# A change to a kernel

A Trainium2 kernel in Tile for eight cores. Each change is traced through the code before it is run; then its result is given, and at the end why.

## The reference

~~~python
import jax, jax.numpy as jnp
from jax import lax
import numpy as np
D_MODEL = 2048
BATCH = 1
SEQ = 512
DEPTH = 1
PLE_DIM = 256
MIX_WIDTH = D_MODEL
HG_KEY = 128
HG_VAL = 128
HG_WIDTH = MIX_WIDTH // 2
HG_HEADS = HG_WIDTH // HG_KEY
ATT_HEAD_DIM = 128
ATT_WIDTH = MIX_WIDTH - HG_WIDTH
ATT_HEADS = ATT_WIDTH // ATT_HEAD_DIM
DILATED_BRANCHES = ((128, 1), (512, 4), (2048, 16))
ATT_BLOCK = 128
CHUNK = 64
D_FF = 5632
CONV_WIDTH = 3
EPS = 1e-6
IN_SIZES = (HG_WIDTH, HG_WIDTH, HG_WIDTH, HG_WIDTH, ATT_WIDTH, ATT_WIDTH, ATT_WIDTH)
IN_COLS = sum(IN_SIZES)
kernel_name = 'hymba_style_hgrn2_dilated_attn_trunk'
def rms_norm(x, w):
    x32 = x.astype(jnp.float32)
    y = x32 * lax.rsqrt(jnp.mean(x32 * x32, axis=-1, keepdims=True) + EPS)
    return (y * w.astype(jnp.float32)).astype(x.dtype)
def hgrn2_mixer(q_raw, f_raw, i_raw, g_raw, lb, norm_w):
    B, S, _ = q_raw.shape
    f32 = jnp.float32
    q = jax.nn.silu(q_raw.astype(f32)).reshape(B, S, HG_HEADS, HG_KEY)
    lbh = lb.astype(f32).reshape(HG_HEADS, HG_KEY)
    f = lbh + (1.0 - lbh) * jax.nn.sigmoid(f_raw.astype(f32).reshape(B, S, HG_HEADS, HG_KEY))
    k = 1.0 - f
    logf = jnp.log(f)
    v = i_raw.astype(f32).reshape(B, S, HG_HEADS, HG_VAL)
    n_chunks = S // CHUNK
    def to_chunks(t):
        return t.reshape(B, n_chunks, CHUNK, HG_HEADS, t.shape[-1]).transpose(1, 0, 3, 2, 4)
    qc, kc, vc = to_chunks(q), to_chunks(k), to_chunks(v)
    bc = jnp.cumsum(to_chunks(logf), axis=3)
    causal = jnp.tril(jnp.ones((CHUNK, CHUNK), dtype=bool))
    def step(state, xs):
        qt, kt, vt, bt = xs
        inter = jnp.einsum('bhck,bhkv->bhcv', qt * jnp.exp(bt), state)
        rel = bt[:, :, :, None, :] - bt[:, :, None, :, :]
        decay = jnp.exp(jnp.where(causal[:, :, None], rel, -jnp.inf))
        scores = jnp.einsum('bhtk,bhsk,bhtsk->bhts', qt, kt, decay)
        intra = jnp.einsum('bhts,bhsv->bhtv', scores, vt)
        b_last = bt[:, :, -1, :]
        new_state = jnp.exp(b_last)[..., None] * state + jnp.einsum(
            'bhsk,bhsv->bhkv', kt * jnp.exp(b_last[:, :, None, :] - bt), vt)
        return new_state, inter + intra
    s0 = jnp.zeros((B, HG_HEADS, HG_KEY, HG_VAL), f32)
    _, oc = lax.scan(step, s0, (qc, kc, vc, bc))
    o = oc.transpose(1, 0, 3, 2, 4).reshape(B, S, HG_HEADS, HG_VAL)
    o = o * lax.rsqrt(jnp.mean(o * o, axis=-1, keepdims=True) + EPS)
    o = o.reshape(B, S, HG_WIDTH) * norm_w.astype(f32) * jax.nn.silu(g_raw.astype(f32))
    return o.astype(q_raw.dtype)
def dilated_branch(q, k, v, window, dilation):
    B, Sp, H, E = q.shape
    span = window // dilation
    nb = Sp // dilation // ATT_BLOCK
    def to_blocks(t):
        return t.reshape(B, nb, ATT_BLOCK, dilation, H, E).transpose(0, 3, 4, 1, 2, 5)
    def with_prev(t):
        prev = jnp.pad(t[:, :, :, :-1], ((0, 0), (0, 0), (0, 0), (1, 0), (0, 0), (0, 0)))
        return jnp.concatenate([prev, t], axis=4)
    qb = to_blocks(q)
    kw, vw = with_prev(to_blocks(k)), with_prev(to_blocks(v))
    s = jnp.einsum('brhnqe,brhnke->brhnqk', qb, kw) * (E ** -0.5)
    qi = jnp.arange(ATT_BLOCK)[:, None]
    kj = jnp.arange(2 * ATT_BLOCK)[None, :]
    dist = ATT_BLOCK + qi - kj
    blk = jnp.arange(nb)[:, None, None]
    valid = (dist >= 0) & (dist <= span) & ((blk > 0) | (kj >= ATT_BLOCK)[None])
    s = jnp.where(valid, s, -jnp.inf)
    lse = jax.nn.logsumexp(s, axis=-1)
    o = jnp.einsum('brhnqk,brhnke->brhnqe', jnp.exp(s - lse[..., None]), vw)
    o = o.transpose(0, 3, 4, 1, 2, 5).reshape(B, Sp, H, E)
    lse = lse.transpose(0, 3, 4, 1, 2).reshape(B, Sp, H)
    return o, lse
def dilated_attention_mixer(q_raw, k_raw, v_raw):
    B, S, _ = q_raw.shape
    unit = ATT_BLOCK * max(d for _, d in DILATED_BRANCHES)
    Sp = -(-S // unit) * unit
    def prep(t):
        t = t.astype(jnp.float32).reshape(B, S, ATT_HEADS, ATT_HEAD_DIM)
        return jnp.pad(t, ((0, 0), (0, Sp - S), (0, 0), (0, 0)))
    q, k, v = prep(q_raw), prep(k_raw), prep(v_raw)
    branches = [dilated_branch(q, k, v, w, d) for w, d in DILATED_BRANCHES]
    outs = jnp.stack([o for o, _ in branches])
    lses = jnp.stack([l for _, l in branches])
    wts = jax.nn.softmax(lses, axis=0)
    o = jnp.einsum('nbsh,nbshe->bshe', wts, outs)[:, :S]
    return o.reshape(B, S, ATT_WIDTH).astype(q_raw.dtype)
def conv_gated_mlp(u, w_up, conv_w, conv_b, w_down):
    S = u.shape[1]
    up = u @ w_up
    pad = jnp.pad(up, ((0, 0), (CONV_WIDTH - 1, 0), (0, 0)))
    up = conv_b + sum(pad[:, j:j + S] * conv_w[j] for j in range(CONV_WIDTH))
    gate, val = jnp.split(up, 2, axis=-1)
    return (jax.nn.gelu(gate, approximate=True) * val) @ w_down
def setup_float32(seed: int = 0) -> dict:
    key = jax.random.key(0)
    ks = jax.random.split(key, 20)
    f32 = jnp.float32
    def nrm(k, shape, scale):
        return jax.random.normal(k, shape, f32) * scale
    def gain(k, shape):
        return 1.0 + 0.05 * jax.random.normal(k, shape, f32)
    L = DEPTH
    return {
        'x': nrm(ks[0], (BATCH, SEQ, D_MODEL), 1.0),
        'p': nrm(ks[1], (DEPTH, BATCH, SEQ, PLE_DIM), 1.0),
        'ln_mix_pre': gain(ks[2], (L, D_MODEL)),
        'w_in': nrm(ks[3], (L, D_MODEL, IN_COLS), D_MODEL ** -0.5),
        'lb_logits': nrm(ks[4], (L, HG_WIDTH), 0.1),
        'hgrn_norm': gain(ks[5], (L, HG_WIDTH)),
        'w_out': nrm(ks[6], (L, MIX_WIDTH, D_MODEL), MIX_WIDTH ** -0.5),
        'ln_mix_post': gain(ks[7], (L, D_MODEL)),
        'ln_ffn_pre': gain(ks[8], (L, D_MODEL)),
        'w_up': nrm(ks[9], (L, D_MODEL, 2 * D_FF), D_MODEL ** -0.5),
        'conv_w': nrm(ks[10], (L, CONV_WIDTH, 2 * D_FF), CONV_WIDTH ** -0.5),
        'conv_b': nrm(ks[11], (L, 2 * D_FF), 0.02),
        'w_down': nrm(ks[12], (L, D_FF, D_MODEL), D_FF ** -0.5),
        'ln_ffn_post': gain(ks[13], (L, D_MODEL)),
        'w_pe': nrm(ks[14], (L, PLE_DIM, D_MODEL), PLE_DIM ** -0.5),
        'w_pg': nrm(ks[15], (L, D_MODEL, D_MODEL), D_MODEL ** -0.5),
    }
def reference_float32(x, p, ln_mix_pre, w_in, lb_logits, hgrn_norm, w_out, ln_mix_post,
              ln_ffn_pre, w_up, conv_w, conv_b, w_down, ln_ffn_post, w_pe, w_pg):
    lb_all = jnp.cumsum(jax.nn.softmax(lb_logits.astype(jnp.float32), axis=0), axis=0)
    lb_all = lb_all - lb_all[0]
    split_at = [int(c) for c in np.cumsum(IN_SIZES)[:-1]]
    h = x
    for l in range(DEPTH):
        u = rms_norm(h, ln_mix_pre[l])
        hq, hf, hi, hg, aq, ak, av = jnp.split(u @ w_in[l], split_at, axis=-1)
        o_rec = hgrn2_mixer(hq, hf, hi, hg, lb_all[l], hgrn_norm[l])
        o_att = dilated_attention_mixer(aq, ak, av)
        mixed = jnp.concatenate([o_rec, o_att], axis=-1) @ w_out[l]
        h = h + rms_norm(mixed, ln_mix_post[l])
        y = conv_gated_mlp(rms_norm(h, ln_ffn_pre[l]), w_up[l], conv_w[l], conv_b[l], w_down[l])
        h = h + rms_norm(y, ln_ffn_post[l])
        h = h + (p[l] @ w_pe[l]) * jax.nn.sigmoid(h @ w_pg[l])
    return h
_drawn_inputs = setup_float32
def setup_float32(seed=0):
    import zlib
    import numpy as np
    out = dict(_drawn_inputs(seed))
    spreads = {}
    factors = {'conv_b': 3.571}
    for name, (base, spread) in spreads.items():
        noise = np.random.default_rng([zlib.crc32(name.encode()), seed]).standard_normal(out[name].shape)
        drawn = base * np.exp(spread * noise) if base else spread * noise
        out[name] = __import__('jax').numpy.asarray(drawn.astype(out[name].dtype))
    for name, factor in factors.items():
        out[name] = (out[name] * factor).astype(out[name].dtype)
    return out
def setup_inputs():
    return {k: jnp.asarray(v).astype(jnp.bfloat16) for k, v in setup_float32(0).items()}
def reference(**inputs):
    out = reference_float32(**{k: v.astype(jnp.float32) for k, v in inputs.items()})
    return jax.tree.map(lambda v: v.astype(jnp.bfloat16), out)
~~~

## The kernel

This version passes the check below. Parts that the changes do not touch are left out, as marked.

~~~python
import math
import numpy as np
import ml_dtypes
import concourse.bass as bass
import concourse.tile as tile
from concourse import mybir
BF = mybir.dt.bfloat16
F32 = mybir.dt.float32
AF = mybir.ActivationFunctionType
OP = mybir.AluOpType
AX = mybir.AxisListType
GROUPS = [list(range(8))]
EPS = 1e-6
D = 2048
S = 512
# ... lines 16 to 21 left out
def _constants():
    bf = ml_dtypes.bfloat16
    p = np.arange(128)
    ident = np.eye(128, dtype=np.float32)
# ... lines 26 to 44 left out
    return ident.astype(bf), cb.astype(bf), np.concatenate([hi, lo], axis=1), bd
def kernel(tc, ins, outs):
# ... lines 47 to 50 left out
    cb_d = nc.inline_tensor(cb_np, name="hk_const_bf")
    ab_d = nc.inline_tensor(ab_np, name="hk_abias")
    bd_d = nc.inline_tensor(bd_np.astype(np.float32), name="hk_bd")
    NCB = cb_np.shape[1]
    pid = nc.sync.partition_id()
    V, A, P, T, SY = nc.vector, nc.scalar, nc.gpsimd, nc.tensor, nc.sync
    def gate(dma, on):
        tc.add_manual_dep(dma.ins, on.ins.name,
                          mybir.DependencyInfo(mybir.DependencyClass.Sync, mybir.DependencyReason.DATA),
                          reason="bulk load kept out of an exchange")
    with (
        tc.tile_pool(name="keep", bufs=1) as kp,
        tc.tile_pool(name="psum", bufs=8, space=bass.MemoryType.PSUM) as pp,
    ):
        def psum(shape, dt=F32):
            return pp.tile(shape, dt, name="ps", tag="ps")
        identt = kp.tile([128, 128], BF, name="identt")
        cst = kp.tile([128, NCB], BF, name="cst")
        abias_t = kp.tile([128, 1024], BF, name="abias")
        bd_t = kp.tile([128, 128], F32, name="bd")
        onesf_t = kp.tile([128, 128], F32, name="onesf")
        ident = identt[:, :]
        hmask = cst[:, 0:384]
        sel = cst[:, 384:448].rearrange("p (j c) -> p j c", j=2)
        ones_bf = cst[:, 448:576]
        abias = abias_t[:, :]
        bd = bd_t[:, :]
        onesf = onesf_t[:, :]
        epsc = kp.tile([128, 1], F32, name="epsc")
        mhalf = kp.tile([128, 1], F32, name="mhalf")
        V.memset(epsc[:], EPS)
        V.memset(mhalf[:], -0.5)
        V.memset(onesf[:], 1.0)
        wz = onesf_t[:].bitcast(BF)
        CA, CB = 384, FC - 384
        wupA = kp.tile([128, 16, 2 * CA], BF, name="wupA")
        wupB = kp.tile([128, 16, 2 * CB], BF, name="wupB")
        par = kp.tile([128, 44], F32, name="par")
        lnp = kp.tile([128, 3, 512], BF, name="lnp")
        xs = kp.tile([128, 2, 512], BF, name="xs")
        oT = kp.tile([128, 2, 2, 2, 128], BF, name="oT")
        rvt = [[kp.tile([128, D], BF, name=f"rv{h}{j}") for j in range(2)] for h in range(2)]
        Ut = [kp.tile([128, 8, 512], BF, name=f"U{h}") for h in range(2)]
        woutb = kp.tile([128, 2, D], BF, name="woutb")
        xsum = [kp.tile([128, 1], F32, name=f"xsum{h}") for h in range(2)]
        ybuf = [kp.tile([128, D], BF, name=f"y{i}") for i in range(2)]
        p1_cm = tc.tile_pool(name="p1", bufs=1)
        p1 = p1_cm.__enter__()
        r1 = p1.tile([16, 128], BF, name="r1")
# ... lines 100 to 129 stand in the diff
        SY.dma_start(out=abias_t[:], in_=ab_d[:, :])
        for k in range(2):
            SY.dma_start(out=woutb[:, k, :], in_=ins["w_out"][0, bass.ds(pid * 128 + k * 1024, 128), :])
        SY.dma_start(out=bd_t[:], in_=bd_d[:, :])
        wupr = ins["w_up"][0].rearrange("(k p) n -> p k n", p=128)
        def load_wup(ks, part, gv):
            t, c0, cw = (wupA, 0, CA) if part == 0 else (wupB, CA, CB)
            return SY.dma_start(out=t[:, ks:ks + 8, gv * cw:(gv + 1) * cw],
                                in_=wupr[:, ks:ks + 8, bass.ds(pid * FC + gv * DFF + c0, cw)])
        lns = ("ln_mix_post", "ln_ffn_pre", "ln_ffn_post")
        small = []
        for h in range(2):
            small.append((xs[:, h, :], ins["x"][0, bass.ds(pid * 32 + h * 256, 32), :].rearrange("t (c f) -> c t f", c=4)))
        for i, nm in enumerate(lns):
            small.append((lnp[:, i, :], ins[nm][0].rearrange("(c f) -> c f", c=4).unsqueeze(1).to_broadcast([4, 32, 512])))
        for gv in range(2):
            off = pid * FC + gv * DFF
            small.append((r2[gv * 15:gv * 15 + 15, :],
                          ins["conv_w"][0, :, bass.ds(off, 640)].rearrange("q (n p) -> q n p", p=128)))
            small.append((r2[30 + gv * 5:35 + gv * 5, :], ins["conv_b"][0, bass.ds(off, 640)].rearrange("(n p) -> n p", p=128)))
            small.append((r2[40:43, gv * 64:gv * 64 + 64], ins["conv_w"][0, :, bass.ds(off + 640, 64)]))
            small.append((r2[43:44, gv * 64:gv * 64 + 64], ins["conv_b"][0:1, bass.ds(off + 640, 64)]))
        small.reverse()
        def load_small(n):
            for _ in range(min(n, len(small))):
                o, i = small.pop()
                SY.dma_start(out=o, in_=i)
        load_small(99)
        load_wup(0, 0, 0)
        lw = p1.tile([128, 17], F32, name="lw")
# ... lines 160 to 241 stand in the diff
        p1 = p1b_cm.__enter__()
        p1c_cm = tc.tile_pool(name="p1c", bufs=1, side="right")
        pf = p1c_cm.__enter__()
        def f32t(nm, tag=None, bufs=1):
            return pf.tile([128, S], F32, name=nm, tag=tag or nm, bufs=bufs)
        def bft(nm, pool=None):
            return (pool or p1).tile([128, S], BF, name=nm)
        smask = bft("smask", pf)
        P.memset(smask[:], 1.0)
        P.memset(smask[:].rearrange("p (c t) -> p c t", t=128)[:, :, 0:1], 0.0)
# ... lines 252 to 261 stand in the diff
            A.activation(tmp, x, AF.Abs)
            A.activation(tmp, tmp, AF.Exp, scale=-1.0)
            A.activation(tmp, tmp, AF.Ln, bias=1.0)
        def ls_dve(dst, x, tmp):
            V.scalar_tensor_tensor(out=dst, in0=x, scalar=0.0, in1=tmp, op0=OP.min, op1=OP.subtract)
        V.tensor_mul(fx[:], accf[:], rbc[:])
        ls_act(fx[:], tmpa[:])
        logf = tmpa
        ls_dve(logf[:], fx[:], tmpa[:])
        V.tensor_mul(qx[:], accq[:], rbc[:])
        ls_act(qx[:], tmpq[:])
        V.tensor_tensor_scan(bcum[:], smask[:], logf[:], 0.0, op0=OP.mult, op1=OP.add)
        V.tensor_sub(fx[:], logf[:], fx[:])
        A.activation(kb[:], fx[:], AF.Exp)
# ... lines 276 to 285 stand in the diff
                A.mul(vt[:, c, slot, :], ps[:, c, :], rstd[:, c:c + 1])
        pi = proj_tm_mm(2, range(4))
        accg = psum([128, S])
        proj_fm_k(accg, 4, KA, 0, 256)
        def level(l):
            m = LEVELS[l]
            dd = pf.tile([128, S], F32, name="dd", tag="dd", bufs=3)
            ee = pf.tile([128, S], BF, name="ee", tag="ee", bufs=3)
            n = S // (2 * m)
            bv = bcum[:].rearrange("p (n u) -> p n u", u=2 * m)
            dv = dd[:].rearrange("p (n u) -> p n u", u=2 * m)
            ev = ee[:].rearrange("p (n u) -> p n u", u=2 * m)
            ref = bv[:, :, m - 1:m].to_broadcast([128, n, m])
            eng = V if l in (1, 3, 6) else P
            eng.tensor_tensor(dv[:, :, 0:m], ref, bv[:, :, 0:m], op=OP.subtract)
            eng.tensor_tensor(dv[:, :, m:], bv[:, :, m:], ref, op=OP.subtract)
            A.activation(ee[:], dd[:], AF.Exp)
# ... lines 303 to 311 left out
        A.activation(tmpq[:], tmpq[:], AF.Exp)
# ... lines 313 to 320 left out
        V.tensor_tensor(vt[:, :, 0, :], pi[:], rstd[:].unsqueeze(2).to_broadcast([128, 4, 128]), op=OP.mult)
# ... lines 322 to 332 left out
        gx = p1.tile([128, S], F32, name="gx"); sg = p1.tile([128, S], F32, name="sg"); gm = p1.tile([128, 256], F32, name="gm")
        H0, H1 = slice(0, 256), slice(256, 512)
        V.tensor_mul(gx[:, H0], accg[:, H0], rbc[:, H0])
        l5[0]()
        l5[1]()
        dl = pf.tile([128, S], F32, name="dl", tag="dd", bufs=3)
        P.tensor_tensor(dl[:].rearrange("p (c t) -> p c t", t=128),
                        b3[:, :, 127:128].to_broadcast([128, 4, 128]), b3, op=OP.subtract)
        eb = pf.tile([128, S], BF, name="eb", tag="ee", bufs=3)
        A.activation(eb[:], bcum[:], AF.Exp)
        el = pf.tile([128, S], BF, name="el", tag="ee", bufs=3)
        A.activation(el[:], dl[:], AF.Exp)
        elast = p1.tile([128, 4], F32, name="elast")
        A.activation(elast[:], b3[:, :, 127], AF.Exp)
        qe = bft("qe")
        kh = bft("kh")
        def inter_factors():
            P.tensor_tensor(qe[:], qb[:], eb[:], op=OP.mult)
            V.tensor_mul(kh[:], kb[:], el[:])
        def gate1_pre():
            P.tensor_scalar(gm[:], gx[:, 256:512], 0.0, None, op0=OP.min)
            P.tensor_scalar(gx[:, 256:512], gx[:, 256:512], lw[:, 16:17], None, op0=OP.mult)
        def gate1_mid():
            P.tensor_tensor(gm[:], gm[:], sg[:, 256:512], op=OP.subtract)
            A.activation(sg[:, 256:512], gm[:], AF.Exp)
        def gate1_end():
            P.tensor_tensor(sg[:, 256:512], sg[:, 256:512], gx[:, 256:512], op=OP.mult)
        def g_gate2(h):
            sl = slice(h * 256, h * 256 + 256)
            V.scalar_tensor_tensor(out=sg[:, sl], in0=gx[:, sl], scalar=lw[:, 16:17], in1=sg[:, sl],
                                   op0=OP.mult, op1=OP.mult)
        aqk = p1.tile([128, 2, S], BF, name="aqk")
        def scale_q(sl, acc):
            V.scalar_tensor_tensor(out=aqk[:, 0, sl], in0=acc[:, sl], scalar=128.0 ** -0.5, in1=rbc[:, sl],
                                   op0=OP.mult, op1=OP.mult)
        Asc = p1.tile([128, 7, 4, 64], BF, name="Asc")
        Adg = bft("Adg")
        def diag_scores():
            ps = psum([128, 4, 128])
            for c in range(4):
                sl = slice(c * 128, (c + 1) * 128)
                T.matmul(ps[:, c, :], lhsT=kb[:, sl], rhs=qb[:, sl], start=True, stop=True)
            V.tensor_tensor(Adg[:].rearrange("p (c t) -> p c t", t=128), ps[:],
                            ident.unsqueeze(1).to_broadcast([128, 4, 128]), op=OP.mult)
        def level_scores(l):
            ps = psum([128, 4, 64])
# ... lines 379 to 390 left out
        class Att:
# ... lines 392 to 394 left out
            def bias(self):
# ... lines 396 to 418 left out
            def norm(self, n):
# ... lines 420 to 422 left out
                V.tensor_scalar(dn[:], ident, mx[:, 2:3], None, op0=OP.mult)
                self.prs[n][1] = dn
            def trans(self, n):
                i = self.ii[n]
                pr, dn = self.prs[n]
                pt = psum([128, 4, 128])
                for jb in range(i + 1):
                    T.matmul(pt[:, jb, :], lhsT=pr[:, jb * 128:(jb + 1) * 128], rhs=dn[:], start=True, stop=True)
                ptb = p1.tile([128, 4, 128], BF, name="ptb", tag="ptb", bufs=2)
                A.copy(ptb[:, 0:i + 1, :], pt[:, 0:i + 1, :])
                self.prs[n][0] = ptb
            def pv(self, out=True):
                self.pvs = []
                for i, (ptb, _) in zip(self.ii, self.prs):
                    pv = psum([128, 128])
                    for jb in range(i + 1):
                        T.matmul(pv[:], lhsT=vt[:, jb, 1, :], rhs=ptb[:, jb, :], start=(jb == 0), stop=(jb == i))
# ... lines 440 to 446 left out
        class Hgrn:
            def __init__(self, h):
                self.h = h
            def out(self):
                h = self.h
                po = psum([128, 2, 128])
                for c2 in range(2):
                    c = 2 * h + c2
                    v = vt[:, c, 0, :]
                    T.matmul(po[:, c2, :], lhsT=v, rhs=Adg[:, c * 128:(c + 1) * 128], start=(c2 == 0), stop=False,
                             skip_group_check=True)
                    if c > 0:
                        T.matmul(po[:, c2, :], lhsT=stb[:, c - 1, :], rhs=qe[:, c * 128:(c + 1) * 128],
                                 start=False, stop=False, skip_group_check=True)
                    for l, m in enumerate(LEVELS):
                        ov = po[:, c2, :].rearrange("p (n u) -> p n u", u=2 * m)[:, :, m:]
                        T.matmul(ov, lhsT=v, rhs=Asc[:, l, c, :], start=False, stop=(l == 6 and c2 == 1),
                                 skip_group_check=True)
                self.po = po[:].rearrange("p c t -> p (c t)")
            def square(self):
                self.osq = p1.tile([128, 256], BF, name="osq", tag="osq", bufs=1)
                A.activation(self.osq[:], self.po, AF.Square)
            def fin(self):
                h = self.h
                pm = psum([128, 256])
                T.matmul(pm[:], lhsT=ones_bf, rhs=self.osq[:], start=True, stop=True)
                rs = p1.tile([128, 256], F32, name="rs", tag="rs", bufs=1)
                A.activation(rs[:], pm[:], AF.Ln, bias=epsc[:])
                A.activation(rs[:], rs[:], AF.Exp, scale=-0.5)
# ... lines 476 to 486 left out
        def partial(lhs_list, rhs_list, accs, ks):
            nk = len(lhs_list)
            for ks_ in ks:
                for n in range(4):
                    for k in ks_:
                        T.matmul(accs[n][:], lhsT=lhs_list[k], rhs=rhs_list[k][:, n * 512:(n + 1) * 512],
                                 start=(k == 0), stop=(k == nk - 1))
        def evac_send(cc, accs, h, j, sems, who="VAVA", cuts=None):
            y = ybuf[ycount[0] % 2]
            ycount[0] += 1
            last = {}
            for n, e in enumerate(who):
                c0, cw = n * 512, 512
                for e1 in e:
                    w = cw // len(e)
                    sl, src = slice(c0, c0 + w), accs[n][:, c0 - n * 512:c0 - n * 512 + w]
                    last[e1] = V.tensor_copy(y[:, sl], src) if e1 == "V" else A.copy(y[:, sl], src)
                    c0 += w
            rv = rvt[h][j]
            cuts = cuts or [D * q // len(sems) for q in range(len(sems))] + [D]
            for c0, c1, sem in zip(cuts, cuts[1:], sems):
                inc = cc.remote_dma_broadcast_einops(rv[:, c0:c1], y[:, c0:c1], remote_sem=sem,
                                                     rearrange="R (S t) f -> S (R t) f", sizes={"t": 16})
                cc.wait_inc(sem, inc, acquire=[rv[:, c0:c1]])
            evac_send.last = list(last.values())
        def allgather(cc, dst, src, sem):
            inc = cc.remote_dma_broadcast_einops(dst, src, remote_sem=sem, repeat="R p f -> S p R f")
            cc.wait_inc(sem, inc, acquire=[dst])
        def wout_mm(h, j, ks=((0, 1),), accs=None):
            o = (1, 0) if h == 0 else (0, 1)
# ... lines 517 to 525 stand in the diff
        stf = p1.tile([128, 3, 128], F32, name="stf")
        stb = p1.tile([128, 3, 128], BF, name="stb")
# ... lines 528 to 534 stand in the diff
                V.tensor_copy(stf[:, 0, :], psd[:, 0, :])
            else:
                V.scalar_tensor_tensor(out=stf[:, c, :], in0=stf[:, c - 1, :], scalar=elast[:, c:c + 1],
                                       in1=psd[:, c, :], op0=OP.mult, op1=OP.add)
            V.tensor_copy(stb[:, c, :], stf[:, c, :])
        pav = proj_tm_mm(3, (0, 1))
        accs = [psum([128, S]) for i in range(2)]
        proj_fm_k(accs[0], 5, KA, 0, 256)
        diag_scores()
        level_scores(0)
        level_scores(1)
        level_scores(2)
        level_scores(3)
        level_scores(4)
        scale_q(H0, accs[0])
        proj_fm_k(accs[1], 6, KA, 0, 256)
        inter_factors()
        ls_act(gx[:, H0], sg[:, H0])
        V.tensor_mul(aqk[:, 1, H0], accs[1][:, H0], rbc[:, H0])
        pkh = psum([128, 4, 128], BF)
        for c in range(3):
            T.transpose(pkh[:, c, :], kh[:, c * 128:(c + 1) * 128], ident)
        at0.bias()
        at0.scores()
        A.copy(khT[:], pkh[:, 0:3, :])
        proj_tm_evac(pav, 1, (0, 1))
# ... lines 561 to 564 left out
        sp = sp_cm.__enter__()
# ... lines 566 to 568 left out
        wpe = sp.tile([128, 2, D], BF, name="wpe")
        prow = sp.tile([32, 2, 256], BF, name="prow")
        pT = sp.tile([128, 2, 2, 32], BF, name="pT")
        for h in range(2):
            SY.dma_start(out=prow[:, h, :], in_=ins["p"][0, 0, bass.ds(pid * 32 + h * 256, 32), :])
        for k in range(2):
            SY.dma_start(out=wpe[:, k, :], in_=ins["w_pe"][0, k * 128:(k + 1) * 128, :])
        def p_trans():
            for h in range(2):
                psp = psum([128, 2, 32], BF)
                for kk in range(2):
                    T.transpose(psp[:, kk, :], prow[:, h, kk * 128:(kk + 1) * 128], ident[0:32, 0:32])
                V.tensor_copy(pT[:, h, :, :], psp[:])
        def p_embed(h):
            pe = psum([128, 512])
            for kk in range(2):
                for c in range(4):
                    T.matmul(pe[32 * c:32 * c + 32, :], lhsT=pT[:, h, kk, :], rhs=wpe[:, kk, c * 512:(c + 1) * 512],
                             start=(kk == 0), stop=(kk == 1))
            A.mul(peh[:, h, :], pe[:], 0.5)
# ... lines 589 to 592 left out
        accg1 = psum([128, S])
        proj_k(accg1, 4, range(0, 4))
        psd = psum([128, 3, 128])
        for c in range(3):
            T.matmul(psd[:, c, :], lhsT=khT[:, c, :], rhs=vt[:, c, 0, :], start=True, stop=True)
        ls_dve(sg[:, H0], gx[:, H0], sg[:, H0])
        A.activation(sg[:, H0], sg[:, H0], AF.Exp)
# ... lines 600 to 604 left out
        for h in range(2):
            P.tensor_tensor(xw[h][:], xs[:, h, :], lnp[:, 1, :], op=OP.mult)
# ... lines 607 to 619 left out
        evac_send(cc, a, 0, 0, cc.sems[0:1], "AVAV")
        a = wout_mm(0, 1)
        evac_send(cc, a, 0, 1, cc.sems[1:3], "AVAV")
        first = evac_send.last
        for ks, part, gv in ((8, 0, 0), (0, 0, 1), (8, 0, 1)):
            d = load_wup(ks, part, gv)
            [gate(d, g) for g in first]
            first = []
        V.tensor_mul(gx[:, H1], accg1[:, H1], rbc[:, H1])
        ls_act(gx[:, H1], sg[:, H1])
        gate1_pre()
        for h in range(2):
            jk = sp.tile([128, 512], BF, name="jk", tag="jk", bufs=2)
            A.activation(jk[:], xs[:, h, :], AF.Square, accum_out=xsum[h][:])
        gate1_mid()
        gate1_end()
# ... lines 636 to 641 stand in the diff
            Y = [psum([128, 256]) for _ in range(2)]
            for q in range(2):
                for c in range(4):
                    for j in range(2):
                        T.matmul(Y[q][32 * c:32 * c + 32, :], lhsT=sel[:, j, :],
                                 rhs=rvs[j][:, c * 512 + q * 256:c * 512 + q * 256 + 256],
                                 start=(j == 0), stop=(j == 1))
            return Y
        def weigh(Y, t1, w, st, mid=None):
            for q in (0, 1):
                if q == 1 and mid is not None:
                    mid()
                V.tensor_mul(t1[:, q * 256:q * 256 + 256], Y[q][:], w[:, q * 256:q * 256 + 256])
                jk = sp.tile([128, 512], BF, name="jk", tag="jk", bufs=2)
                A.activation(jk[:, 0:256], Y[1 - q][:], AF.Square, accum_out=st[:, 1 - q:2 - q])
        def rnorm(st):
            ps = psum([128, 1])
            for q in range(2):
                T.matmul(ps[:], lhsT=bd, rhs=st[:, 1 - q:2 - q], start=(q == 0), stop=(q == 1))
            V.tensor_scalar(st[:, 2:3], ps[:], 1.0 / D, EPS, op0=OP.mult, op1=OP.add)
            P.tensor_tensor(st[:, 2:3], st[:, 2:3], mhalf[:], op=OP.pow)
            return st[:, 2:3]
        def to_feature_major(src, nm):
            ps = psum([128, 4, 128], BF)
            for fc in range(4):
                T.transpose(ps[:, fc, :], src[:, fc * 128:(fc + 1) * 128], ident)
            t = sp.tile([128, 4, 4, 32], BF, name=nm, tag="fm", bufs=2)
            to_feature_major.last = V.tensor_copy(t[:].rearrange("p a b c -> p (a b c)"), ps[:].rearrange("p a b -> p (a b)"))
            return t
        class Chain:
            def __init__(self, h):
                self.h = h
            def a(self):
                h = self.h
                self.Y = reduce_parts(rvt[h])
                st = sp.tile([128, 4], F32, name="st4", tag="st4", bufs=2)
                self.t1 = sp.tile([128, 512], F32, name="t1", tag="t1", bufs=2)
                self.tw = sp.tile([128, 512], F32, name="tw", tag="tw", bufs=1)
                weigh(self.Y, self.t1, lnp[:, 0, :], st)
                P.tensor_tensor(self.tw[:], self.t1[:], lnp[:, 1, :], op=OP.mult)
                jk = sp.tile([128, 512], BF, name="jk", tag="jk", bufs=2)
                V.scalar_tensor_tensor(out=jk[:], in0=self.t1[:], scalar=2.0, in1=xs[:, h, :],
                                       op0=OP.mult, op1=OP.mult, accum_out=st[:, 2:3])
                jk = sp.tile([128, 512], BF, name="jk", tag="jk", bufs=2)
                A.activation(jk[:], self.t1[:], AF.Square, accum_out=st[:, 3:4])
                self.st = st
            def b(self, mid=None):
                h = self.h
                ps = psum([128, 3])
                T.matmul(ps[:], lhsT=bd, rhs=self.st[:, 1:4], start=True, stop=False, skip_group_check=True)
                T.matmul(ps[:, 0:1], lhsT=bd, rhs=self.st[:, 0:1], start=False, stop=True, skip_group_check=True)
                r = sp.tile([128, 8], F32, name="rr", tag="rr", bufs=2)
                px = psum([128, 1])
                T.matmul(px[:], lhsT=bd, rhs=xsum[h][:], start=True, stop=True)
                V.tensor_scalar(r[:, 4:5], ps[:, 0:1], 1.0 / D, EPS, op0=OP.mult, op1=OP.add)
                V.tensor_scalar(r[:, 0:3], ps[:, 0:3], 1.0 / D, None, op0=OP.mult)
                P.tensor_tensor(r[:, 4:5], r[:, 4:5], mhalf[:], op=OP.pow)
                V.tensor_scalar(xsum[h][:], px[:], 1.0 / D, EPS, op0=OP.mult, op1=OP.add)
                if mid is not None:
                    mid()
                V.tensor_scalar(r[:, 5:6], r[:, 2:3], r[:, 4:5], r[:, 1:2], op0=OP.mult, op1=OP.add)
                V.tensor_scalar(r[:, 5:6], r[:, 5:6], r[:, 4:5], xsum[h][:], op0=OP.mult, op1=OP.add)
                P.tensor_tensor(r[:, 5:6], r[:, 5:6], mhalf[:], op=OP.pow)
                V.scalar_tensor_tensor(out=self.tw[:], in0=self.tw[:], scalar=r[:, 4:5], in1=xw[h][:],
                                       op0=OP.mult, op1=OP.add)
                self.r = r
            def c(self):
# ... lines 709 to 711 left out
                V.tensor_scalar(u2[:], self.tw[:], r[:, 5:6], None, op0=OP.mult)
                self.u2 = u2
            def d(self):
# ... lines 715 to 717 left out
                if h == 0:
                    for q in range(2):
                        sl = slice(q * 256, q * 256 + 256)
                        allgather(cc, Ut[h][:, :, sl], uf[:, sl], cc.sems[5 + q])
                else:
                    allgather(cc, Ut[h][:], uf, cc.sems[7])
            def e(self):
                h = self.h
                V.scalar_tensor_tensor(out=hres[h][:], in0=self.t1[:], scalar=self.r[:, 4:5], in1=xs[:, h, :],
                                       op0=OP.mult, op1=OP.add)
        ch0, ch1 = Chain(0), Chain(1)
        ch0.a()
        pav = psum([128, 4, 128])
        at1.bias()
        at1.scores()
        at1.soft_v(0)
        at1.soft_a(0)
        at1.soft_v(1)
        ch0.b(lambda: at1.norm(0))
        at1.soft_a(1)
        hg1.out()
        hg1.square()
        av1(2)
# ... lines 741 to 747 stand in the diff
        ch0.d()
        hg1.gated()
        at1.trans(1)
        p_embed(0)
        proj_tm_evac(pav, 1, (2, 3))
        a10 = wout_mm(1, 0, ((0,),))
        at1.pv()
        p_embed(1)
        wout_mm(1, 0, ((1,),), a10)
        evac_send(cc, a10, 1, 0, cc.sems[3:4], "AVAV")
        evac_send(cc, wout_mm(1, 1), 1, 1, cc.sems[4:5], "AVAV")
        ps = psum([128, 44], BF)
        T.transpose(ps[:], r2[:], ident[0:44, 0:44])
        V.tensor_copy(par[:], ps[:])
        A.preload_act_table_set("gelu_apprx_tanh_and_others")
        p1b_cm.__exit__(None, None, None)
        p1_cm.__exit__(None, None, None)
        p2_cm = tc.tile_pool(name="p2", bufs=1, reuse_waits="tile")
        p2 = p2_cm.__enter__()
        wdn = p2.tile([128, 6, D], BF, name="wdn")
        wpgA = p2.tile([128, NPA, D], BF, name="wpgA")
# ... lines 769 to 771 left out
        def upconv(h, n):
            ps = psum([128, 256])
# ... lines 774 to 779 left out
            for fc in range(4):
                for c in range(4):
                    for (t, p0, cw, c0) in cols:
                        T.matmul(ps[p0:p0 + cw, :], lhsT=t[:, c * 4 + fc, c0:c0 + cw],
                                 rhs=Ut[h][:, :, (fc * 4 + c) * 32:(fc * 4 + c) * 32 + 32],
                                 start=(fc == 0 and c == 0), stop=(fc == 3 and c == 3))
            u = p2.tile([128, 258], F32, name="u", tag="u", bufs=4)
            P.tensor_copy(u[:, 0:2], hists[:, n, :])
            cv = p2.tile([128, 256], F32, name="cv", tag="cv", bufs=4)
            A.copy(u[:, 2:258], ps[:])
            A.activation(cv[:], ps[:], AF.Identity, bias=prm(3, n), scale=prm(2, n))
            if h == 0:
                P.tensor_copy(hists[:, n, :], u[:, 256:258])
# ... lines 793 to 798 left out
        def conv(ucv, n):
            u, cv = ucv
            V.scalar_tensor_tensor(out=cv[:], in0=u[:, 1:257], scalar=prm(1, n), in1=cv[:], op0=OP.mult, op1=OP.add)
            V.scalar_tensor_tensor(out=cv[:], in0=u[:, 0:256], scalar=prm(0, n), in1=cv[:], op0=OP.mult, op1=OP.add)
# ... lines 803 to 805 left out
        def up_post(h, n, us):
            p0 = 0 if n < 5 else 64
            if n < 5:
                cg = conv(us[0], n)
                cv = conv(us[1], 5 + n)
                src = cg[:]
            else:
                cv = conv(us[0], 10)
                src = cv[0:64, :]
            gg = p2.tile([128, 256], F32, name="gg", tag="gg", bufs=2)
            A.activation(gg[p0:128, :], src, AF.Gelu_apprx_tanh)
# ... lines 817 to 820 left out
        def up(h, pre={}, post={}):
            pend = None
            for n in range(6):
# ... lines 824 to 826 left out
                if pend is not None:
# ... lines 828 to 832 left out
        def down_mm(h, j):
            accs = [psum([128, 512]) for _ in range(4)]
# ... lines 835 to 839 left out
            first, last = {}, {}
# ... lines 841 to 871 left out
        cm2 = tc.collective(replica_groups=GROUPS, shared_outs=[rvt[0][0][:], rvt[0][1][:], rvt[1][0][:], rvt[1][1][:],
                                                                Ut[0][:]], sems=10)
        cc = cm2.__enter__()
        for j in range(2):
            evac_send(cc, down_mm(0, j), 0, j, cc.sems[j:j + 1])
        class Tail:
            def __init__(self, h):
                self.h = h
            def a(self, pre=None, mid=None):
# ... lines 881 to 884 left out
                self.t1 = sp.tile([128, 512], F32, name="t1", tag="t1", bufs=2)
# ... lines 886 to 888 left out
            def c(self):
                self.h2b = sp.tile([128, 512], BF, name="h2b", tag="u2", bufs=2)
                for q in range(2):
                    sl = slice(q * 256, q * 256 + 256)
                    V.scalar_tensor_tensor(out=self.h2b[:, sl], in0=self.t1[:, sl], scalar=self.r,
                                           in1=hres[self.h][:, sl], op0=OP.mult, op1=OP.add)
            def d(self):
                self.hT = sp.tile([128, 4, 4, 32], BF, name="hT", tag="fm", bufs=2)
                for q in range(2):
# ... lines 898 to 901 left out
                    dst = self.hT[:, q * 2:q * 2 + 2, :, :].rearrange("p a b c -> p (a b c)")
# ... lines 903 to 907 left out
            def pg(self, q, steps=range(16)):
                if 0 in steps:
                    self.G = psum([128, 256])
                for i in steps:
# ... lines 912 to 915 left out
                    for c in range(4):
                        c0 = c * 512 + q * 256
# ... lines 918 to 922 left out
            def gate(self, q):
                V.tensor_mul(self.th[:], self.th[:], peh[:, self.h, q * 256:q * 256 + 256])
            def fin(self, cc, q, dst, sem):
                ob = p2.tile([128, 256], BF, name="ob", tag="ob", bufs=4)
                V.tensor_add(ob[:], self.t1[:, q * 256:q * 256 + 256], self.th[:])
                allgather(cc, dst, ob[:], sem)
            def store(self, q, fin, split=False):
                h = self.h
                for c in range(4):
                    c0 = c * 512 + q * 256
# ... lines 933 to 943 left out
        evac_send(cc, down_mm(1, 0), 1, 0, cc.sems[2:3])
        evac_send(cc, down_mm(1, 1), 1, 1, cc.sems[3:6], ("V", "A", "A", "VA"), (0, 1024, 1536, D))
# ... lines 946 to 949 left out
        tl1.a(lambda: tl0.gate(0), lambda: tl0.fin(cc, 0, fins[0], cc.sems[6]))
# ... lines 951 to 958 left out
        tl0.fin(cc, 1, fins[1], cc.sems[7])
        tl1.e()
        for q in range(2):
# ... lines 962 to 964 left out
            tl1.fin(cc, q, fins[2 + q], cc.sems[8 + q])
# ... lines 966 to 972 left out
~~~

## The check

Each version is built for the chip and then run in the instruction-level simulator with its race detector on. The run must end, and the outputs must be finite and agree with the reference within bounds. A version can fail by a data race, a semaphore race, a deadlock, NaN or inf, wrong values, a read of memory that it has not written, or a refusal by the build. The simulator fills memory that was never written with NaN and refuses most reads of bytes that still belong to an earlier tile. Tile gives a tile its slot at its first write; tiles of one tag take their slots in the order in which the code first writes them, while other ready work may be reordered; a deadlock over slots is found when the kernel is built. The race detector takes semaphore waits and drains, with what follows from them, as order. Queue order serves between TensorE's matmuls and transposes, except in the row-tile case below; on another engine it does not order a compute instruction's write after an earlier compute instruction's read, whatever the distance. It also counts as data races, when nothing orders them, two engines on one PSUM bank and 32-partition quadrant, reads included; two matmuls from different row tiles of one tiling mode into one bank and quadrant; and two Pool instructions in which different Q7 cores both read or both write the same 16 partitions, the cores being counted from each operand's start partition. A wait on an engine's compute instruction covers its earlier compute instructions. Most reads of SBUF or PSUM bytes last written under another tensor's name are refused, padding included.

## Change 1, to the kernel above

~~~diff
--- before.py
+++ after.py
@@ -100,30 +100,37 @@
         r1g = p1.tile([1, 128], BF, name="r1g")
         r2 = p1.tile([44, 128], BF, name="r2")
         win = p1.tile([128, 7, 16, 128], BF, name="win")
-        xT = p1.tile([128, 16, S], BF, name="xT")
+        xT = p1.tile([128, 4, S, 4], BF, name="xT")
         p1a_cm = tc.tile_pool(name="p1a", bufs=1)
         p1a = p1a_cm.__enter__()
-        xr = p1a.tile([128, 4, D], BF, name="xr")
+        rr = p1a.tile([16, S, 2], BF, name="rr")
+        ones1 = p1a.tile([1, 128], BF, name="ones1")
+        xr = p1a.tile([128, 1024], BF, name="xr")
         MS = tc.manual_schedule(engines={mybir.EngineType.PE, mybir.EngineType.Activation, mybir.EngineType.DVE,
                                          mybir.EngineType.Pool, mybir.EngineType.SP})
         MS.__enter__()
+        cm1 = tc.collective(replica_groups=GROUPS, shared_outs=[xT[:], rr[:], rvt[0][0][:], rvt[0][1][:], rvt[1][0][:],
+                                                                rvt[1][1][:], Ut[0][:], Ut[1][:]], sems=13)
+        cc = cm1.__enter__()
         A.dma_start(out=identt[:], in_=id_d[:, :])
-        SY.dma_start(out=r1[0:16, :], in_=ins["ln_mix_pre"][0].rearrange("(k p) -> k p", p=128))
-        SY.dma_start(out=xr[:, 0, :], in_=ins["x"][0, 0:128, :])
+        A.dma_start(out=r1[0:16, :], in_=ins["ln_mix_pre"][0].rearrange("(k p) -> k p", p=128))
+        A.dma_start(out=cst[:], in_=cb_d[:, :])
         A.preload_act_table_set("natural_log_exp_and_others")
-        for t in range(1, 4):
-            SY.dma_start(out=xr[:, t, :], in_=ins["x"][0, t * 128:(t + 1) * 128, :])
+        xsrc = ins["x"][0, bass.ds(pid * 64, 64), :].rearrange("t (b f c) -> f t b c", f=2, c=256)
+        for f in range(2):
+            SY.dma_start(out=xr[f * 64:f * 64 + 64, :].rearrange("t (b c) -> t b c", b=4), in_=xsrc[f])
+        winr = ins["w_in"][0].rearrange("(k p) n -> p k n", p=128)
+        def load_win(j, base, khs=(0, 1)):
+            for kh in khs:
+                d = SY.dma_start(out=win[:, j, kh * 8:kh * 8 + 8, :],
+                                 in_=winr[:, kh * 8:kh * 8 + 8, bass.ds(pid * 128 + base * 1024, 128)])
+            return d
+        load_win(0, 1)
+        load_win(1, 0, (0,))
+        gated_load = load_win(1, 0, (1,))
         SY.dma_start(out=r1g[0:1, :], in_=ins["hgrn_norm"][0:1, bass.ds(pid * 128, 128)])
-        winr = ins["w_in"][0].rearrange("(k p) n -> p k n", p=128)
-        def load_win(j, base):
-            for kh in range(2):
-                SY.dma_start(out=win[:, j, kh * 8:kh * 8 + 8, :],
-                             in_=winr[:, kh * 8:kh * 8 + 8, bass.ds(pid * 128 + base * 1024, 128)])
-        load_win(0, 1)
-        load_win(1, 0)
         load_win(2, 2)
         load_win(4, 3)
-        SY.dma_start(out=cst[:], in_=cb_d[:, :])
         load_win(3, 6)
         load_win(5, 4)
         load_win(6, 5)
@@ -160,82 +167,78 @@
         ps = psum([128, 17], BF)
         T.transpose(ps[:, 0:16], r1[0:16, :], ident[0:16, 0:16])
         V.tensor_copy(lw[:, 0:16], ps[:, 0:16])
-        ssq = p1.tile([128, 8], F32, name="ssq")
+        ssq = p1.tile([128, 1], F32, name="ssq")
         V.memset(ssq[:], 0.0)
+        V.memset(ones1[:], 1.0)
         rstd = p1.tile([128, 4], F32, name="rstd")
-        def x_sumsq(eng, t, c0, c1, col):
-            junk = p1a.tile([128, D], BF, name="junk", tag="junk", bufs=2)
-            if eng is A:
-                A.activation(junk[:, c0:c1], xr[:, t, c0:c1], AF.Square, accum_out=ssq[:, col:col + 1])
-            else:
-                eng.scalar_tensor_tensor(out=junk[:, c0:c1], in0=xr[:, t, c0:c1], scalar=1.0, in1=xr[:, t, c0:c1],
-                                         op0=OP.mult, op1=OP.mult, accum_out=ssq[:, col:col + 1])
+        rbc = p1.tile([128, S], F32, name="rbc")
+        dg = p1a.tile([128, 128], F32, name="dg")
+        rl = p1a.tile([128, 64], F32, name="rl")
+        rhl = p1a.tile([16, 64, 2], BF, name="rhl")
+        xn = p1a.tile([128, 4, 256], BF, name="xn")
+        junk = p1a.tile([128, 1024], BF, name="junk")
         def warm(n):
             ps = psum([128, 512])
             for _ in range(n):
                 for q in range(2):
                     T.matmul(ps[:, q * 256:q * 256 + 256], lhsT=wz[:, 0:128], rhs=wz, start=True, stop=True)
-        dg = p1a.tile([128, 4, 128], F32, name="dg")
-        rbc = p1.tile([128, S], F32, name="rbc")
-        psr, psr3 = psum([128, S]), psum([128, 128])
-        def x_trans(t, kb8, na=0):
-            ps = psum([128, 8, 128], BF)
-            for k8 in range(8):
-                k = kb8 * 8 + k8
-                T.transpose(ps[:, k8, :], xr[:, t, k * 128:(k + 1) * 128], ident)
-            k = kb8 * 8
-            nv = 8 - na
-            if nv:
-                V.tensor_tensor(xT[:, k:k + nv, t * 128:(t + 1) * 128], ps[:, 0:nv, :],
-                                lw[:, k:k + nv].unsqueeze(2).to_broadcast([128, nv, 128]), op=OP.mult)
-            for k8 in range(nv, 8):
-                A.mul(xT[:, k + k8, t * 128:(t + 1) * 128], ps[:, k8, :], lw[:, k + k8:k + k8 + 1])
-        def x_diag(t):
-            P.tensor_tensor(dg[:, t, :], ident, ssq[:, t:t + 1].to_broadcast([128, 128]), op=OP.mult)
-        def x_bcast(t):
-            T.matmul(psr[:, t * 128:(t + 1) * 128] if t < 3 else psr3[:], lhsT=onesf, rhs=dg[:, t, :], start=True, stop=True)
-        def x_rstd(last):
-            sl, src = (slice(384, 512), psr3[:]) if last else (slice(0, 384), psr[:, 0:384])
-            A.activation(rbc[:, sl], src, AF.Ln, bias=epsc[:], scale=1.0 / D)
-            A.activation(rbc[:, sl], rbc[:, sl], AF.Exp, scale=-0.5)
+        def xrhs(k, t0, t1):
+            return xT[:, k // 4, t0:t1, 2 * (k % 2) + (k % 4) // 2]
+        def xlhs(k, c):
+            return xrhs(k, c * 128, c * 128 + 128)
         def proj_fm_k(acc, j, ks, t0=0, t1=S):
             for k in ks:
-                T.matmul(acc[:, t0:t1], lhsT=win[:, j, k, :], rhs=xT[:, k, t0:t1], start=(k == 0), stop=(k == 15))
-        K0, K1, KA = range(0, 8), range(8, 16), range(16)
+                T.matmul(acc[:, t0:t1], lhsT=win[:, j, k, :], rhs=xrhs(k, t0, t1), start=(k == 0), stop=(k == 15))
+        def spread(dst, src, sem):
+            inc = cc.remote_dma_broadcast_einops(dst, src, remote_sem=sem, repeat="R p f -> S p R f")
+            cc.wait_inc(sem, inc, acquire=[dst])
+        KA = range(16)
+        lwv = lw[:, 0:16].rearrange("p (b f c) -> p b c f", f=2, c=2)
+        def x_chunk(b):
+            ps = psum([128, 2, 2, 64], BF)
+            for c in range(2):
+                T.transpose(ps[:, c, :, :].rearrange("p f t -> p (f t)"), xr[:, b * 256 + c * 128:b * 256 + c * 128 + 128],
+                            ident)
+            d = V.tensor_tensor(xn[:, b, :].rearrange("p (t c f) -> p c f t", c=2, f=2), ps[:],
+                                lwv[:, b, :, :].unsqueeze(3).to_broadcast([128, 2, 2, 64]), op=OP.mult)
+            spread(xT[:, b, :, :].rearrange("p (r t) k -> p r (t k)", r=8), xn[:, b, :], cc.sems[8 + b])
+            return d
+        warm(4)
+        A.activation(junk[:], xr[:], AF.Square, accum_out=ssq[:])
+        x_chunk(0)
+        x_chunk(1)
+        x_chunk(2)
+        gate(gated_load, x_chunk(3))
+        V.tensor_scalar(dg[:], ident, ssq[:], None, op0=OP.mult)
+        warm(2)
+        psr = psum([128, 64])
+        for f in range(2):
+            T.matmul(psr[:], lhsT=onesf, rhs=dg[:, f * 64:f * 64 + 64], start=(f == 0), stop=(f == 1))
+        A.activation(rl[:], psr[:], AF.Ln, bias=epsc[:], scale=1.0 / D)
+        A.activation(rl[:], rl[:], AF.Exp, scale=-0.5)
+        V.tensor_copy(rhl[:, :, 0], rl[0:16, :])
+        V.tensor_sub(rhl[:, :, 1], rl[0:16, :], rhl[:, :, 0])
+        spread(rr[:].rearrange("p (r t) a -> p r (t a)", r=8), rhl[:].rearrange("p t a -> p (t a)"), cc.sems[12])
+        warm(8)
         accf = psum([128, S])
-        x_sumsq(A, 0, 0, D, 0)
-        warm(4)
-        x_trans(0, 0)
-        x_trans(0, 1)
-        warm(1)
-        x_trans(1, 0)
-        x_sumsq(A, 1, 0, D, 1)
-        x_trans(1, 1)
-        x_diag(0)
-        warm(1)
-        x_trans(2, 0)
-        x_sumsq(A, 2, 0, D, 2)
-        x_diag(1)
-        x_trans(2, 1)
-        warm(1)
-        x_trans(3, 0)
-        x_sumsq(A, 3, 0, D, 3)
-        x_diag(2)
-        x_trans(3, 1, 8)
-        x_bcast(0)
-        proj_fm_k(accf, 0, K0, 0, 384)
-        x_bcast(1)
-        x_bcast(2)
-        x_rstd(False)
-        x_diag(3)
-        proj_fm_k(accf, 0, range(8, 13), 0, 384)
-        x_bcast(3)
-        x_rstd(True)
-        proj_fm_k(accf, 0, range(13, 16), 0, 384)
+        accq = psum([128, S])
+        for b in range(3):
+            proj_fm_k(accf, 0, KA[4 * b:4 * b + 4])
+            proj_fm_k(accq, 1, KA[4 * b:4 * b + 4])
+        proj_fm_k(accf, 0, KA[12:])
+        psr, prs = psum([128, S]), psum([128, 4])
+        for q in range(2):
+            T.matmul(psr[:], lhsT=ones1[:], rhs=rr[0:1, :, q], start=(q == 0), stop=(q == 1))
+        A.copy(rbc[:], psr[:])
+        for c in range(4):
+            for q in range(2):
+                T.matmul(prs[:, c:c + 1], lhsT=rr[0:1, c * 128:(c + 1) * 128, q], rhs=ones1[0:1, 0:1],
+                         start=(q == 0), stop=(q == 1))
+        V.tensor_copy(rstd[:], prs[:])
         psg = psum([128, 1], BF)
         T.transpose(psg[:], r1g[:], ident[0:1, 0:1])
         V.tensor_copy(lw[:, 16:17], psg[:])
-        proj_fm_k(accf, 0, KA, 384, 512)
+        proj_fm_k(accq, 1, KA[12:])
         p1a_cm.__exit__(None, None, None)
         p1b_cm = tc.tile_pool(name="p1b", bufs=1, reuse_waits="tile")
         pk = p1
@@ -252,10 +255,6 @@
         KF = pf.tile([128, 7, S], BF, name="KF")
         P.memset(KF[:].bitcast(F32), 0.0)
         QF = pf.tile([128, 7, 256], BF, name="QF")
-        V.tensor_scalar(rstd[:], ssq[:, 0:4], 1.0 / D, EPS, op0=OP.mult, op1=OP.add)
-        P.tensor_tensor(rstd[:], rstd[:], mhalf[:].to_broadcast([128, 4]), op=OP.pow)
-        accq = psum([128, S])
-        proj_fm_k(accq, 1, KA)
         fx = f32t("fx", "raw", 2); tmpa = f32t("tmpa", "tmp", 2); bcum = f32t("bcum")
         qx = f32t("qx", "raw", 2); tmpq = f32t("tmpq", "tmp", 2); qb = bft("qb", pf); kb = bft("kb", pf)
         def ls_act(x, tmp):
@@ -276,10 +275,11 @@
         vt = p1.tile([128, 4, 2, 128], BF, name="vt")
         def proj_tm_mm(j, cs):
             ps = psum([128, 4, 128])
-            for c in cs:
-                for k in range(16):
-                    T.matmul(ps[:, c, :], lhsT=xT[:, k, c * 128:(c + 1) * 128], rhs=win[:, j, k, :],
-                             start=(k == 0), stop=(k == 15))
+            for kh in range(2):
+                for c in cs:
+                    for k in range(kh * 8, kh * 8 + 8):
+                        T.matmul(ps[:, c, :], lhsT=xlhs(k, c), rhs=win[:, j, k, :],
+                                 start=(k == 0), stop=(k == 15), skip_group_check=True)
             return ps
         def proj_tm_evac(ps, slot, cs):
             for c in cs:
@@ -517,9 +517,6 @@
             accs = accs or [psum([128, 512]) for _ in range(4)]
             partial([oT[:, q, h, j, :] for q in o], [woutb[:, q, :] for q in o], accs, ks)
             return accs
-        cm1 = tc.collective(replica_groups=GROUPS, shared_outs=[rvt[0][0][:], rvt[0][1][:], rvt[1][0][:], rvt[1][1][:],
-                                                                Ut[0][:], Ut[1][:]], sems=8)
-        cc = cm1.__enter__()
         at0, at1, hg0, hg1 = Att(0), Att(1), Hgrn(0), Hgrn(1)
         def proj_k(acc, j, ks):
             proj_fm_k(acc, j, ks, 256, 512)
@@ -528,7 +525,7 @@
         khT = p1.tile([128, 3, 128], BF, name="khT")
         def av1(c):
             for k in range(16):
-                T.matmul(pav[:, c, :], lhsT=xT[:, k, c * 128:(c + 1) * 128], rhs=win[:, 3, k, :],
+                T.matmul(pav[:, c, :], lhsT=xlhs(k, c), rhs=win[:, 3, k, :],
                          start=(k == 0), stop=(k == 15))
         def state(c):
             if c == 0:
@@ -636,6 +633,7 @@
         acc0, acc1 = psum([128, S]), psum([128, S])
         proj_k(acc0, 5, KA)
         scale_q(H1, acc0)
+        p_trans()
         proj_k(acc1, 6, KA)
         V.tensor_mul(aqk[:, 1, H1], acc1[:, H1], rbc[:, H1])
         def reduce_parts(rvs):
@@ -741,7 +739,6 @@
         at1.trans(0)
         hg1.fin()
         av1(3)
-        p_trans()
         ch0.c()
         at1.norm(1)
         hg1.pregate()
~~~

### Trace

1. Hunks in order.
 - Hunk 1: `xT` becomes `[128, 4, S, 4]`. `rr` and `ones1` are new in `p1a`, and `xr` shrinks to `[128, 1024]`. The collective `cm1` opens here with `sems=13`. `r1` and `cst` load from ACT. Each core loads only its 64 tokens, and a `gated_load` is kept.
 - Hunk 2: the local norm and transposes are replaced by `x_chunk`, `spread`, a hi/lo bf16 exchange of the row scale in `rr`, and interleaved `accf`/`accq` projections.
 - Hunk 3: the old `rstd` computation and the old `accq` are removed.
 - Hunk 4: `proj_tm_mm` gets a split k loop with `skip_group_check=True`.
 - Hunk 5: the old `cm1` opening is removed.
 - Hunk 6: `av1` uses `xlhs`.
 - Hunks 7 and 8: `p_trans()` moves ahead of `proj_k(acc1, 6, KA)`.

2. Does the x layout hold? `xsrc` splits a feature as b·512 + f·256 + c. `xr` row f·64+t, column b·256+c receives it. `x_chunk(b)` transposes 128-column block c, so row p of `ps[:, c, f, t]` is feature 512b+256f+128c+p, which is k = 4b+2f+c. `lwv` uses `(b f c)`, which is the same k. `xn` stores it at t·4+2c+f. `xrhs` reads `2 * (k % 2) + (k % 4) // 2`: for k=0 this is 0; for k=6 (b=1, f=1, c=0) it is 1; for k=15 it is 3. All three match 2c+f.

3. Does the gather put tokens in the right place? The destination view is `p (r t) k -> p r (t k)` with r=8, shape [128, 8, 256], and the source is [128, 256]. Rank r lands at tokens 64r to 64r+63, the same 64 that `pid * 64` loaded. This is consistent.

4. Semaphores. `x_chunk` uses indices 8, 9, 10 and 11, and `rr` uses 12. The printed later sends of `cm1` use 0, 1:3, 3, 4, 5+q and 7. All 13 fit and the new ones share none. Each has one increment source and one `wait_inc` with `acquire=[dst]`, so projections read `xT` after the arrival. What barrier `cm1` raises on entry is not printed; the declared `shared_outs` include both `xT` and `rr`.

5. Could `gated_load` hang? It sits on SP ahead of later loads and waits on the Vector op of `x_chunk(3)`. That op needs `xr` (earlier on SP), `identt` and `r1` (both from ACT), and `lw[:, 0:16]` (PE transpose, then Vector copy). The Vector memsets need nothing. `lw[:, 16:17]` needs `r1g`, which is loaded behind the gate, but that copy comes later on Vector. If the sends also lay on SP behind the gate, `x_chunk(3)` still writes its own slice of `xn` and waits for no send. No printed line closes a cycle.

6. Row scale. `ssq` holds a half-row sum for (f, t), accumulated by ACT after the Vector memset. `dg` is the diagonal of it. The two fp32 matmuls with `onesf` add column f·64+t for f=0 and 1, giving the full sum over 2048 features. `rl` is its inverse root. `rhl` holds hi and lo parts in bf16, and `rr` carries 16 partitions of which row 0 is read. `ones1` is memset before use. `psr` is [128, 512] fp32, one bank, with start on q=0 and the add on q=1.

7. `prs` has four groups in one bank. Each c runs q=0 with start and then q=1 before the next c. The start of c=1 clears the bits of column 0, but column 0 receives no further matmul and its data stays. This is harmless because each group finishes first.

8. PSUM slots. At the end of hunk 2 `accf`, `accq`, `psr`, `prs` and `psg` are live, 5 of 8. Vector and ACT release the last three. No slot cycle is visible.

9. Now `proj_tm_mm(2, range(4))`, where the same question of bank bits returns. `ps = psum([128, 4, 128])` is 4·128·4 = 2048 bytes, exactly one bank, over all four quadrants. The order is now:
 - kh=0, c=0: k=0 with `start=True`, then k=1 to 7 accumulate into columns 0 to 127.
 - kh=0, c=1: k=0 with `start=True` into columns 128 to 255.
 - kh=0, c=2, then c=3: again `start=True` at k=0.
 - kh=1, c=0: k=8 with `start=False` into columns 0 to 127.

 The Trainium skill's PSUM page states that a first matmul clears the written bits of the whole 2 KiB bank on the quadrants it writes, and that a later matmul without that flag overwrites where the bit is clear. When k=8 comes to c=0, the bits of columns 0 to 127 were cleared by the starts of c=1, c=2 and c=3. The k=8 product therefore replaces the sum of k=0 to 7.

10. The trip continues. k=8 sets c=0's bits, and k=9 to 15 add. Block 0 ends with k=8 to 15 only. Block 1 was cleared by the starts of c=2 and c=3, so it also loses k=0 to 7. Block 2 was cleared by c=3's start. Block 3 is the last to start, keeps its bits, and sums all 16 terms. Three of four token blocks hold half of the contraction.

11. Does another line save it? `start=(k == 0)` is issued once per c, not once per bank. `skip_group_check=True` silences the check on open groups. No memset precedes. `Hgrn.out` shows the pattern that survives interleaving: `start=(c2 == 0)` alone. In the old `proj_tm_mm` each c completed its k loop before the next began, so the clear did no harm; the swap of loops removes that.

12. Where it goes: `V.tensor_tensor(vt[:, :, 0, :], pi[:], ...)` puts the half sums in the HGRN values for tokens 0 to 383. `proj_tm_mm(3, (0, 1))` likewise loses k=0 to 7 for c=0, so the attention values of tokens 0 to 127 are wrong. The numbers are finite, and the missing half is about half of the variance, which RMS normalisation cannot restore. Nothing in PSUM is unwritten, so no NaN or refused read follows.

13. The rest, briefly. `av1` runs all 16 k for one c, so it is sound; its c=2 and c=3 each finish in turn. `p_trans` moves earlier but after the printed `prow` loads and `sp` opening; its two banks join `acc0` and `acc1`, and `pT` is read only by the later `p_embed`. `p1a` closes after the reads of `rr`; release of `xn` and `rhl` behind their sends rests on the builder's tracking.

14. Weighing: the overwritten partial sums of step 9 occur on every schedule, because PE order fixes them and no error is raised. The hidden entry barrier and the forward manual dependency are possibilities only, without a line that fails. The forecast is a run that ends with finite outputs that disagree with the reference.

Verdict before the run: it gives wrong values (chance of passing: 4 in 100).

### Result

The version gave wrong values.

~~~text
AssertionError: relative error 5.085441e-01 > 2e-2
assert 0.5085441402854738 < 0.02
~~~

## Trying a fix

Steps 9 and 10 already found this fault: in `proj_tm_mm` the starts of c=1 to 3 clear the bank's bits before k=8 of block 0. The message's 0.5085 against the bound 0.02 fits blocks that lost k=0 to 7, half of the contraction. A repair must clear the bank only once per call.

~~~diff
--- before.py
+++ after.py
@@ -280,5 +280,6 @@
                     for k in range(kh * 8, kh * 8 + 8):
                         T.matmul(ps[:, c, :], lhsT=xlhs(k, c), rhs=win[:, j, k, :],
-                                 start=(k == 0), stop=(k == 15), skip_group_check=True)
+                                 start=(k == 0 and c == cs[0]), stop=(k == 15 and c == cs[-1]),
+                                 skip_group_check=True)
             return ps
         def proj_tm_evac(ps, slot, cs):
~~~

One start on the first block clears the bank; the k=0 products of the other blocks find clear bits and overwrite, and every later product adds. Both `range(4)` and `(0, 1)` can be indexed. `av1` runs later on the same bank: its start at c=2 clears bits of blocks that are already complete and keeps their data. The risk left is a second fault in the exchange of `xT` and `rr` that the wrong values hid, or an error from the bf16 split of the row scale. Chance of passing: 85 in 100.

The patched version passed the check.

The run confirms that a single start per call of `proj_tm_mm` cures the fault, and no second fault showed; the patched version was not run on a chip. The split k loop stays and no order is added. The forecast's "`av1` runs later on the same bank" is false: a new `pav = psum([128, 4, 128])` stands before `av1(2)`, so its start touches no block of the first `pav` tile. The try's "must clear the bank only once per call" is too strict: the old loop order, in which each block finishes before the next start, would also have been right with four clears, but it takes back the split k loop. No other printed place needs mending.

## Why change 1 failed

The rule that decides the case is in the Trainium skill's PSUM page, measured on trn2: a start clears the written bits of its whole bank in the quadrants written, and a later product of a group whose bits were cleared replaces its partial sum, so no start may come while another group there still has matmuls to add. Before the change, each `c` finished its k loop before the next start, and a finished block keeps its data. A chip would give wrong sums too, without an error.

The trace in hindsight. Steps 9 and 10 decided it and hold, as does step 11, which found no other line that saves the sums.

Step 4 left open the unprinted entry barrier, and step 13 left the release of `xn` and `rhl` to the builder's tracking. The patched version passed with both left as they were, so those doubts produced no report in the simulator, and the forward manual dependency of step 5 did not hang. Step 12's claim on variance is an estimate; the message gives only the total error.

To carry over. When a loop swap interleaves several accumulation groups that share one PSUM bank and quadrant, check that no start comes while another of the groups still has matmuls to add. For groups on disjoint columns it is enough that only the first matmul issued there carries the flag; on trn2 a memset to zero with no start at all also serves. Look above all where `skip_group_check=True` is added.
